# A change to a kernel

A Trainium2 kernel in raw Bass. Each change is traced through the code before it is run; then its result is given, and at the end why.

## The inputs

From the reference program:

~~~python
D_MODEL = 2048
BATCH = 1
SEQ = 256
DEPTH = 1
NSA_HEADS = 8
NSA_KV_HEADS = 2
NSA_GROUP = NSA_HEADS // NSA_KV_HEADS
HEAD_DIM = 128
NSA_DIM = NSA_HEADS * HEAD_DIM
NSA_KV_DIM = NSA_KV_HEADS * HEAD_DIM
CMP_BLOCK = 32
CMP_STRIDE = 16
SEL_BLOCK = 64
SEL_TOPK = 16
WINDOW = 512
WIN_Q_BLOCK = 128
SEL_Q_BLOCK = 64
ROPE_THETA = 10000.0
FORCE_SCORE = 1e9
DN_HEADS = 8
DN_HEAD_DIM = 128
DN_DIM = DN_HEADS * DN_HEAD_DIM
DN_CHUNK = 64
CONV_K = 4
D_FF = -(-(8 * D_MODEL) // (3 * 256)) * 256
NORM_EPS = 1e-6
NEG_INF = -1e30
IN_SPLITS = (NSA_DIM, 6 * NSA_KV_DIM, 3 * NSA_HEADS, 3 * DN_DIM, DN_DIM, DN_HEADS, DN_HEADS, 2 * D_MODEL)
N_IN = sum(IN_SPLITS)
D_MIX = D_MODEL
RWKV_HEAD = 64
RWKV_WIDTH = D_MIX // 2
RWKV_HEADS = RWKV_WIDTH // RWKV_HEAD
DECAY_LORA = 64
AAA_LORA = 64
GATE_LORA = 160
GN_EPS = 64e-5
QK_NOPE = 128
QK_ROPE = 64
V_HEAD = 128
MLA_WIDTH = D_MIX - RWKV_WIDTH
MLA_HEADS = MLA_WIDTH // V_HEAD
Q_LORA = 512
KV_LORA = 512
Q_BLOCK = 128
CONV_W = 3
def setup_inputs(seed=0):
    out = dict(first_inputs(seed))
    for name, value in second_inputs(seed + 1).items():
        if name != "x":
            out[name + "_2"] = value
    return out
def setup_inputs(seed=0):
    import zlib
    import numpy as np
    out = dict(_drawn_inputs(seed))
    spreads = {}
    factors = {'norm1_w': 3.36,
     'dn_norm_w': 6.308,
     'cmp_pe_k': 8.0,
     'cmp_pe_v': 8.0,
     'norm2_w': 3.164,
     'rwkv_w2_2': 30.72,
     'rwkv_k_k_2': 13.705,
     'rwkv_gn_w_2': 10.665,
     'rwkv_gn_b_2': 29.752,
     'mla_q_norm_g_2': 8.0,
     'mla_kv_norm_g_2': 5.349,
     'ffn_conv_b_2': 18.685,
     'rwkv_k_a_2': 2.95,
     'ffn_norm_g_2': 4.994}
    for name, (base, spread) in spreads.items():
        noise = np.random.default_rng([zlib.crc32(name.encode()), seed]).standard_normal(out[name].shape)
        drawn = base * np.exp(spread * noise) if base else spread * noise
        out[name] = jnp.asarray(drawn.astype(out[name].dtype))
    for name, factor in factors.items():
        out[name] = (out[name] * factor).astype(out[name].dtype)
    return out
~~~

## The kernel

This version passes the check below. Parts that the changes do not touch are left out, as marked.

~~~python
import itertools
from contextlib import ExitStack
import numpy as np
import concourse.bass as bass
from concourse import mybir
F32 = mybir.dt.float32
F32R = mybir.dt.float32r
I32 = mybir.dt.int32
ALU = mybir.AluOpType
ACT = mybir.ActivationFunctionType
AX = mybir.AxisListType
MUL, ADD, SUB, MAX = ALU.mult, ALU.add, ALU.subtract, ALU.max
SEQ = 256
DM = 2048
BLK = 1024
# ... lines 16 to 26 left out
STREAMS = 2
OUT = [[0, 1, 2, 3], [8, 9, 10, 11, 12, 13, 14, 15, 4, 5, 6, 7]]
FIRST = [(0, 2), (2, 2), (4, 4), (8, 4), (12, 4)]
LAG = {"PE": 0.23, "DVE": 0.12, "ACT": 0.14, "POOL": 0.12}
# ... lines 31 to 33 left out
INVERSE = [("blk", ("DVE", 2.17), ("PE", 0.25)), ("inv0", ("DVE", 3.75))] \
    + [(f"inv{lev}{x}", ("PE", 0.5), ("DVE", {"3a": 0.45, "3b": 0.7, "4b": 1.1, "5b": 0.95}.get(f"{lev}{x}", 0.28)))
       for lev in range(3, 7) for x in "ab"]
GATES = [("tr", ("PE", 0.57), ("ACT", 0.25)), ("act", ("ACT", 0.26, "exp"), ("DVE", 1.1)), ("exp", ("ACT", 1.83)), ("sp", ("DVE", 1.6)),
         ("cs", ("PE", 0.42), ("ACT", 0.15), ("DVE", 0.1)), ("kdf", ("ACT", 0.15, "exp"))]
DELTA = [("tanh", ("ACT", 1.4, "exp")), ("silu", ("DVE", 1.8)), ("sq", ("ACT", 0.96)), ("ss", ("PE", 1.75), ("ACT", 1.05, "sqrt")),
         ("rec0", ("DVE", 3.27)), ("rec1", ("DVE", 3.27)), ("nrm", ("DVE", 2.8)), ("gb", ("PE", 0.87), ("ACT", 0.52, "exp"), ("DVE", 1.2)),
         ("ge", ("ACT", 2.35, "exp")), ("kk", ("PE", 1.75), ("DVE", 1.63)), ("lt", ("PE", 0.45), ("+POOL", 2.2), ("ACT", 0.5)),
         ("vk", ("PE", 0.67), ("ACT", 0.5), ("DVE", 0.95))] + INVERSE \
# ... lines 43 to 49 stand in the diff
    + [("G0", ("PE", 0.44), ("ACT", 0.2)), ("sa0", ("PE", 0.44), ("ACT", 0.24)), ("o0", ("PE", 1.32), ("ACT", 0.18), ("DVE", 0.27)),
       ("G1", ("PE", 0.66), ("ACT", 0.2)), ("sa1", ("PE", 0.44), ("ACT", 0.24)), ("o1", ("PE", 1.08), ("ACT", 0.2)),
       ("mean", ("PE", 0.43), ("ACT", 0.32)), ("var", ("PE", 0.43), ("ACT", 0.37, "sqrt")), ("fin", ("DVE", 2.12), ("+POOL", 2.6))]
ROPE1 = (("DVE", 2.9),)
# ... lines 54 to 62 stand in the diff
def layout():
    at, out = 0, {}
    for name, n in [
        ("ones", 128), ("norm1", 16), ("eps", 1), ("ident", 128), ("bones", 128), ("centre", 128), ("SU", 128), ("utri", 128), ("MC", 4 * 64), ("B8", 128), ("E8", 8),
        ("zero", 128), ("causal", 128), ("causalT", 128),
        ("head", 2), ("R2", 128), ("cos1", 256), ("sin1", 256), ("inv2", 1), ("cmpmask", 32), ("anyv", 2),
        ("eps128", 1), ("eps64", 1), ("zc", 1), ("halfpi", 1),
        ("norm2", 16), ("normf", 16), ("attn_g", 16), ("ffn_g", 16), ("final_g", 16),
        ("conv", 4 * 24), ("a_log", 8), ("dt_bias", 8), ("dn_norm", 1), ("pe_k", 32), ("pe_v", 32),
        ("w2k", 128), ("w2v", 128), ("mu", 27), ("w0", 8), ("a0", 8), ("k_k", 8), ("k_a", 8), ("r_k", 8),
# ... lines 73 to 85 left out
class Count:
    def __init__(self, sem, known):
        self.sem, self.known, self.n, self.at = sem, known, 0, {}
    def inc(self, *name):
        self.n += 1
        if name:
            assert name not in self.at, name
            self.at[name] = self.n
        return 1
    def after(self, *name):
        return 1 if self.known is None else self.known[name]
    def also(self, *name):
        assert name not in self.at, name
        self.at[name] = self.n
# ... lines 100 to 103 left out
        self.ap, self.n, self.at = ap, n, 0
    def take(self, *dims):
        size = 1
        for d in dims:
            size *= d
        a = self.ap[:, self.at:self.at + size]
        self.at += size
        assert self.at <= self.n, (self.at, self.n)
        return a if len(dims) == 1 else shaped(a, *dims)
class Unit:
    def __init__(self, kind, key, name, kt, bank):
        self.kind, self.key, self.name, self.kt, self.bank = kind, key, name, kt, bank
# ... lines 116 to 145 left out
def plan(banks):
# ... lines 147 to 149 left out
    def rows(kind, key, name, kt, cl, k0=0):
        u = p.unit(kind, key, name, kt)
        per = BLK // len(cl)
# ... lines 153 to 246 left out
    uq = [list(range(192 * h, 192 * h + 128)) for h in range(8)]
# ... lines 248 to 274 left out
    def take(self, c=None, *name):
        b = self.banks[self.n % len(self.banks)]
        self.n += 1
        before = self.freed.get(b)
        self.freed[b] = (c, name)
        return b, before
# ... lines 281 to 292 left out
    for at in itertools.chain(main, [1e9]):
# ... lines 294 to 302 left out
    free, at, given = {e: 0.0 for e in engines}, {e: 0 for e in engines}, {}
# ... lines 304 to 313 left out
        for n, (_, _, needs) in enumerate(steps):
# ... lines 315 to 353 left out
        n, t, of = chain[s]
# ... lines 355 to 388 left out
        assert best is not None, [(e, main[e][at[e]]) for e in engines if at[e] < len(main[e])]
# ... lines 390 to 403 left out
        name, parts, _ = sides[s][n]
# ... lines 405 to 420 left out
def build(nc, known=None):
# ... lines 422 to 433 left out
    for _, _, kt, cl in blocks:
# ... lines 435 to 437 left out
    with ctx:
# ... lines 439 to 474 left out
        ps = [ctx.enter_context(nc.psum_tensor(f"ps{i}", [128, 512], F32)) for i in range(8)]
# ... lines 476 to 487 left out
        ape, aact, adve = count("s_mla_pe"), count("s_mla_act"), count("s_mla_dve")
        s_cst, s_c0, s_pos, s_out, s_lw = sem("s_cst"), sem("s_c0"), sem("s_pos"), sem("s_out"), sem("s_lw")
# ... lines 490 to 505 left out
        def C(name, a=0, b=None):
            at, n = cols[name]
            return cst[:, at + a:at + (n if b is None else b)]
# ... lines 509 to 526 left out
        ar.at = at0
# ... lines 528 to 548 left out
        ar.at = mark1
# ... lines 550 to 557 left out
        ar.at = mark1 + 64 * SEQ
# ... lines 559 to 562 left out
        ar.at = (ar.at + 31) // 16 * 16
        sqs, acc = ar.take(2, 512), ar.take(512)
        ar.at = mark1
        lw0 = ar.take(1024)
        lw12 = yT_[:, 8 * SEQ:16 * SEQ]
        lw = [lw0, lw12[:, 0:1024], lw12[:, 1024:2048]]
        cos_at = u_at + ar.at
        cos2, sin2 = ar.take(SEQ), ar.take(SEQ)
        lh = ar.take(4, SEQ)
        posi = sb("posi", SEQ, I32, at=u_at + ar.at)
        lat_at = u_at + ar.at
        cqT, ckvT, kpe = ar.take(4, SEQ), ar.take(4, SEQ), ar.take(2, SEQ)
# ... lines 575 to 578 left out
        for _ in range(STREAMS):
            w = {}
            w["raw"] = [ar.take(3, 257) for _ in range(2)]
            a0 = ar.at
# ... lines 583 to 604 left out
        qn, qp, kn = flat[:, 0:8, :], flat[:, 8:12, :], flat[:, 16:24, :]
# ... lines 606 to 611 left out
        def need(key, *more):
            return [("data", index[key])] + list(more)
# ... lines 614 to 629 left out
        for name, first, count_, branches in (("nsa", [("nsa", len(sides["nsa"]))], 12, 3),
# ... lines 631 to 633 left out
            for t in range(count_):
# ... lines 635 to 638 left out
                for n_, *x in turn(16 if small else 128 * (i + 1), 1 if name == "nsa" else 2, last):
# ... lines 640 to 642 left out
                    if n_ == "t" and n:
                        needs.append(turns_[name, "o", n - 1])
                    if n_ == "o" and name == "nsa":
                        needs += [turns_[name, "t", t - 1], turns_[name, "t", t - 2]] + need(("vw",))
                    if n_ == "o" and name == "mla":
                        needs += need(("uv", 3)) + [(f"rw{r}", (8 // STREAMS - 1) * len(RECUR) + 1) for r in range(STREAMS)]
                    side.append((n_, x, needs))
                    turns_[name, "o" if n_ == "o" else "t", n if n_ == "o" else t] = (f"{name}{t % 2}", len(side))
        sides["lora"] = [("lora1", [("DVE", 3.3), ("ACT", 0.85, "exp")], need(("lora", 2))), ("lora2", [("DVE", 1.0)], [])]
        sides["trig"] = [("cast", [("DVE", 0.31)], need(("rw", 2, 0))), ("sin0", [("DVE", 1.25)], []), ("sin1", [("DVE", 1.8), ("ACT", 0.32, "sin")], []),
                         ("cos0", [("DVE", 0.9)], []), ("cos1", [("DVE", 1.92), ("ACT", 0.32, "sin")], [])]
        sides["xs"] = [("xs", [("DVE", 0.8)], need(("rw", 7, 2))) for _ in range(8)]
        sides["mx"] = [("mix", [("POOL", 3.1)], need(("rw", q, j))) for q in range(8) for j in range(3)]
        for s in range(STREAMS):
            of = {"lw": [("lora", 2)], "fin": [("mla", 4)]}
            sides[f"rw{s}"] = [(n, x, [("mx", 3 * q + 3)] if n == "dec" else of.get(n, []) if n != "fin" or q >= 4 else [])
# ... lines 659 to 665 stand in the diff
                 units[index[("q", 7)]].first(): [("gates", 1)],
                 mark["uq"]: [("mla", 4)]}
        halves_at = {}
        for x, block_, t, of in (("up0", 0, 0, turns_["nsa", "o", 3]), ("up1", 0, 8, ("dn", len(sides["dn"]))),
                                 ("out1", 1, 8, turns_["mla", "o", 3])):
            for j in range(4):
                halves_at[mark[x] - 4 + j] = [(block_, t + 2 * j, [of])]
        for x, t, of in (("uv", 0, [("rw0", 2 * len(RECUR) + taken), ("rw1", len(RECUR))]),
                         ("uv", 2, [("rw0", 2 * len(RECUR)), ("rw1", 2 * len(RECUR)), ("mla", 7)]),
                         ("out1", 4, [(f"rw{s}", 3 * len(RECUR) + 1) for s in range(STREAMS)]),
                         ("out1", 6, [(f"rw{s}", 4 * len(RECUR)) for s in range(STREAMS)])):
            halves_at.setdefault(mark[x] + {0: 0, 2: 1, 4: -1, 6: 0}[t], []).append((1, t, of))
# ... lines 678 to 695 left out
        before = {}
# ... lines 697 to 699 left out
        for m, (name, _, kt, cl) in enumerate(blocks):
# ... lines 701 to 809 left out
        def _(e):
            def mm(out, l, r, start, stop):
                return e.matmul(out, l, r, start=start, stop=stop)
# ... lines 813 to 961 left out
                mm(ps[3][:, 16:32], ones, g16, True, True).then_inc(gpe.sem, gpe.inc("sums"))
# ... lines 963 to 995 left out
                def take(c, *name):
                    b, before = rota.take(c, *name)
                    if before is not None:
                        e.wait_ge(before[0].sem, before[0].after(*before[1]))
                    return b
# ... lines 1001 to 1024 left out
                    i.then_inc(dpe.sem, dpe.inc("kk", g))
# ... lines 1026 to 1085 left out
                        .then_inc(dpe.sem, dpe.inc("on", g))
# ... lines 1087 to 1106 left out
            def nsa(s):
                take = turns(Rota([3 + s]))
                S_ = Sb[s]
                for turn in range(s, 12, 2):
# ... lines 1111 to 1113 left out
                    kT, nk = (None, ksT, kwT)[br], (16, 128 * (i + 1), 128 * (i + 1))[br]
# ... lines 1115 to 1119 left out
                    per = 4 if br == 0 else 512 // nk
# ... lines 1121 to 1148 left out
            def rwkv(s):
                w = ws[s]
                pc, ac, vc_, qc = rpe[s], ract[s], rdve[s], rpool[s]
                take = turns(Rota([3 + 2 * s, 4 + 2 * s]))
                AR, Bt, Kt = w["AR"], w["B"], w["K"]
                P1, P2, Vp, SAp, G, Br, Kr, S = [w[n] for n in ("P1", "P2", "Vp", "SAp", "G", "Br", "Kr", "S")]
                X, XT, Y = w["X"], w["XT"], w["Y"]
                E, F, yc = w["E"], w["rk"], w["X"].rearrange("p a b -> p (a b)")[:, 0:256]
                sq = w["X"].rearrange("p a b -> p (a b)")[:, 256:512]
                for q in range(s, 8, STREAMS):
                    pcs = slice(128 * q, 128 * q + 128)
                    v = raw_of(q)[:, 2, 1:257]
                    b = take(ac, "a", q)
# ... lines 1162 to 1169 stand in the diff
                    yield "lw"
                    b = take(ac, "rk", q)
                    e.wait_ge(ac.sem, ac.after("kk", q))
                    mm(ps[b][:, 0:256], bones, E, True, True).then_inc(pc.sem, pc.inc("kk", q))
                    yield "kk"
                    b = take(vc_, "bon", q)
                    e.wait_ge(qc.sem, qc.after("rk", q))
                    mm(ps[b][:, 0:256], bones, F, True, True).then_inc(pc.sem, pc.inc("rk", q))
                    yield "rk"
                    b = take(ac, "kr", q)
                    e.wait_ge(vc_.sem, vc_.after("ab", q))
                    tr(ps[b][:, 0:128], v[:, 0:128])
                    tr(ps[b][:, 128:256], v[:, 128:256])
                    mm(ps[b][:, 256:384], Bt[:, 0:128], ident, True, True)
                    mm(ps[b][:, 384:512], Kt[:, 0:128], ident, True, True).then_inc(pc.sem, pc.inc("rows", q))
                    yield "rows"
                    for x, src in ((1, Bt), (2, Kt)):
                        bs = [take(vc_, "p", x, h, q) for h in range(2)]
                        for c in range(2):
                            for h in range(2):
                                hr_ = slice(64 * h, 64 * h + 64)
                                t = mm(ps[bs[h]][:, 256 * c:256 * c + 256], src[hr_, 128 * c:128 * c + 128],
                                       AR[hr_, c, :, :].rearrange("p a b -> p (a b)"), True, True)
                        t.then_inc(pc.sem, pc.inc("p", x, q))
# ... lines 1194 to 1196 left out
                    e.wait_ge(ac.sem, ac.after("kr", q))
                    for c in range(2):
                        b = take(ac, "G", c, q)
                        if c == 1:
                            e.wait_ge(vc_.sem, vc_.after("S", q))
# ... lines 1202 to 1205 left out
                        t.then_inc(pc.sem, pc.inc("G", c, q))
                        yield f"G{c}"
                        b = take(ac, "sa", c, q)
                        e.wait_ge(ac.sem, ac.after("G", c, q))
# ... lines 1210 to 1212 left out
                        t.then_inc(pc.sem, pc.inc("sa", c, q))
                        yield f"sa{c}"
                        b = take(ac, "yc", c, q)
                        e.wait_ge(ac.sem, ac.after("sa", c, q))
# ... lines 1217 to 1222 left out
                        t.then_inc(pc.sem, pc.inc("o", c, q))
                        if c == 0:
# ... lines 1225 to 1228 left out
                            t.then_inc(pc.sem, pc.inc("S", q))
                        yield f"o{c}"
                    b = take(vc_, "yr", q)
                    e.wait_ge(ac.sem, ac.after("yc", 1, q))
                    mm(ps[b][:, 0:256], C("centre"), yc, True, True).then_inc(pc.sem, pc.inc("mean", q))
                    yield "mean"
                    b = take(ac, "rs", q)
                    e.wait_ge(ac.sem, ac.after("sq", q))
                    mm(ps[b][:, 0:256], bones, sq, True, True).then_inc(pc.sem, pc.inc("var", q))
                    yield "var"
            def mla_first():
# ... lines 1240 to 1243 left out
                for c in range(2):
                    b = take(aact, "rs", c)
                    e.wait_ge(adve.sem, adve.after("sq", c))
# ... lines 1247 to 1250 left out
                e.wait_ge(mact.sem, mact.after("free", index[("uq", 11)]))
# ... lines 1252 to 1254 left out
                e.wait_ge(ldve.sem, ldve.after("kpe"))
                rope(kpe[:, 0:1, :], 2, 1)
                yield "rk"
            def mla(s):
                take = turns(Rota([(7, 2)[s]]))
                for n in range(s, 4, 2):
                    a, i = n // 2, s
                    nk = 128 * (i + 1)
                    S = shaped(Sm[s][:, 0:4 * nk], 4, nk)
                    per = 512 // nk
                    if n == s:
                        e.wait_ge(adve.sem, adve.after("kpe"))
                        e.wait_ge(mact.sem, mact.after("free", index[("uk", 7)]))
                    for a0 in range(0, 4, per):
                        b = take(adve, "s", n, a0)
                        o = shaped(ps[b][:, :], per, nk)
# ... lines 1271 to 1277 stand in the diff
                        b = take(aact, "pt", n, j)
                        e.wait_ge(adve.sem, adve.after("p", n))
                        for h in range(4):
                            t = tr(ps[b][:, 128 * h:128 * h + 128], S[:, h, 128 * j:128 * j + 128])
                        t.then_inc(ape.sem, ape.inc("t", n, j))
                        yield "t"
                    b = take(aact, "o", n)
                    if n == s:
# ... lines 1286 to 1298 left out
        def _(e):
            def copy(out, i, scale=1.0):
                return e.activation(out, i, ACT.Copy, scale=scale)
            def taken_in(tag, t):
                if tag == "final_g":
                    copy(flat[:, t, :], xT[:, t, :], scale=C(tag, t, t + 1)).then_inc(mact.sem, mact.inc("hh", tag, t))
                else:
                    copy(hh[:, t, :], xT[:, t, :], scale=C(tag, t, t + 1)).then_inc(mact.sem, mact.inc("hh", tag, t))
                if tag in ("norm2", "ffn_g") and t < 12:
                    copy(aside[:, t, :], xT[:, t, :], scale=C(tag, t, t + 1)).then_inc(mact.sem, mact.inc("aside", tag, t))
# ... lines 1309 to 1320 left out
            def high_of_y(block_, t):
# ... lines 1322 to 1326 left out
                else:
# ... lines 1328 to 1331 left out
                    elif t == 2:
                        e.wait_ge(adve.sem, adve.after("kpe"))
                    else:
                        for s in range(STREAMS):
                            e.wait_ge(rpe[s].sem, rpe[s].after("lw", 6 + s))
                copy(split_tiles(y_high[block_][t], 2), yT[:, t:t + 2, :]).then_inc(mact.sem, mact.inc("yh", block_, t))
            def evac0(u):
# ... lines 1339 to 1356 left out
                if u.kind == "uv":
                    a = key[0]
                    copy(vm[:, :, 256 * a:256 * a + 256], shaped(ps[u.bank][:, :], 2, SEQ)).then_inc(mact.sem, mact.inc("free", u.i))
                    return
                if u.kind in ("cmpkc", "cmpvc"):
                    if u.kind == "cmpvc":
                        e.wait_ge(npe.sem, npe.after("x", "kc"))
                    copy(hidT[0:33, :], ps[u.bank][0:33, 0:128]).then_inc(mact.sem, mact.inc("free", u.i))
# ... lines 1365 to 1394 left out
                elif u.kind == "rw":
                    q, j = key
                    if q >= 2 * STREAMS:
                        e.wait_ge(rpe[q % STREAMS].sem, rpe[q % STREAMS].after("rows", q - 2 * STREAMS))
# ... lines 1399 to 1402 left out
                copy(place_of(u), src).then_inc(mact.sem, mact.inc("free" if one_half(u) else "half", u.i))
# ... lines 1404 to 1497 left out
                e.activation(sp2, sp2, ACT.Exp).then_inc(gact.sem, gact.inc("exp"))
                e.activation(ea, C("a_log"), ACT.Exp).then_inc(gact.sem, gact.inc("ea"))
                e.wait_ge(gact.sem, gact.after("exp"))
# ... lines 1501 to 1503 left out
                e.wait_ge(gpe.sem, gpe.after("sums"))
# ... lines 1505 to 1510 left out
            def deltanet():
# ... lines 1512 to 1515 left out
                for g in range(4):
                    if g:
                        e.wait_ge(dpe.sem, dpe.after("on", g - 1))
                        e.wait_ge(ddve.sem, ddve.after("y", g - 1))
                    e.wait_ge(cdve.sem, cdve.after("conv", 2, g))
                    e.activation(tm, cv, ACT.Tanh, scale=0.5).then_inc(dact.sem, dact.inc("tanh", g))
                    yield "tanh"
                    e.wait_ge(ddve.sem, ddve.after("silu", g))
                    e.activation(tm[:, 0:4, :], cv[:, 0:4, :], ACT.Square, scale=0.5).then_inc(dact.sem, dact.inc("sq", g))
                    yield "sq"
                    for s in range(2):
                        b, _ = rota.take()
                        e.wait_ge(dpe.sem, dpe.after("ss", s, g))
                        e.activation(tm[:, 2 * s:2 * s + 2, :], shaped(ps[b][:, :], 2, SEQ), ACT.Sqrt,
                                     scale=(128.0, 1.0)[s], bias=C(("eps128", "eps")[s]))\
# ... lines 1531 to 1547 left out
                    copy(LTm, shaped(ps[b][:, :], 4, 128)).then_inc(dact.sem, dact.inc("lt", g))
# ... lines 1549 to 1551 left out
                    copy(Vr, shaped(ps[b][:, :], 4, 128)).then_inc(dact.sem, dact.inc("vr", g))
# ... lines 1553 to 1559 left out
                    copy(vn[:, :, 0, :], shaped(ps[b][:, 0:256], 2, 128)).then_inc(dact.sem, dact.inc("vn0", g))
# ... lines 1561 to 1563 left out
                    copy(Sd, shaped(ps[b][:, 0:256], 2, 128)).then_inc(dact.sem, dact.inc("sd", g))
# ... lines 1565 to 1568 left out
                    copy(vn[:, :, 1, :], shaped(ps[b][:, 0:256], 2, 128)).then_inc(dact.sem, dact.inc("vn1", g))
# ... lines 1570 to 1572 left out
                    e.activation(tm[:, 4:6, :], zr[g % 2], ACT.Tanh, scale=0.5).then_inc(dact.sem, dact.inc("z", g))
# ... lines 1574 to 1576 left out
                    copy(tm[:, 0:2, :], shaped(ps[b][:, :], 2, SEQ)).then_inc(dact.sem, dact.inc("oc", g))
                    yield "o"
                    b, _ = rota.take()
                    e.wait_ge(dpe.sem, dpe.after("on", g))
# ... lines 1581 to 1583 left out
            def nsa_first():
                def compress(key, is_k):
# ... lines 1586 to 1590 left out
                    if is_k:
                        copy(kc, ps[3][:, 0:32], scale=0.5).then_inc(nact.sem, nact.inc("c", key))
# ... lines 1593 to 1598 left out
            def nsa(s):
                for turn in range(s, 12, 2):
                    n, br = turn // 3, turn % 3
                    kv, i = n // 2, n % 2
                    nk = (16, 128 * (i + 1), 128 * (i + 1))[br]
# ... lines 1604 to 1620 left out
            def lora():
                e.wait_ge(ldve.sem, ldve.after("head1"))
                e.activation(lh[:, 0, :], lh[:, 0, :], ACT.Tanh).then_inc(lact.sem, lact.inc("w"))
                e.activation(lh[:, 1:3, :], lh[:, 1:3, :], ACT.Tanh, scale=0.5).then_inc(lact.sem, lact.inc("g"))
# ... lines 1625 to 1632 left out
            def rwkv(s):
                w = ws[s]
                pc, ac, vc_, qc = rpe[s], ract[s], rdve[s], rpool[s]
                rota = Rota([3 + 2 * s, 4 + 2 * s])
                Vp, SAp, G, Br, Kr = [w[n] for n in ("Vp", "SAp", "G", "Br", "Kr")]
                LD, A, E, KK, Cc, F = [w[n] for n in ("LD", "A", "E", "KK", "C", "F")]
                yc, sq = [w["X"].rearrange("p a b -> p (a b)")[:, a:a + 256] for a in (0, 256)]
                rs = w["XT"].rearrange("p a b -> p (a b)")[:, 0:256]
                ec = 0.5 * float(np.exp(-0.5))
                for q in range(s, 8, STREAMS):
                    k = raw_of(q)[:, 1, 1:257]
                    b, _ = rota.take()
                    if q > s:
                        e.wait_ge(pc.sem, pc.after("var", q - STREAMS))
                        e.wait_ge(vc_.sem, vc_.after("yr", q - STREAMS))
                    else:
                        e.wait_ge(ldve.sem, ldve.after("k_a"))
                    e.wait_ge(pc.sem, pc.after("lw", q))
                    e.activation(LD, ps[b][:, 0:256], ACT.Tanh, scale=0.5, bias=C("w0", q, q + 1)).then_inc(ac.sem, ac.inc("ld", q))
                    e.activation(A, ps[b][:, 256:512], ACT.Tanh, scale=0.5, bias=C("a0", q, q + 1)).then_inc(ac.sem, ac.inc("a", q))
                    b, _ = rota.take()
                    e.wait_ge(pc.sem, pc.after("lg", q))
                    if q > s:
                        e.wait_ge(qc.sem, qc.after("y", q - STREAMS))
                    copy(w["g"], ps[b][:, 0:256]).then_inc(ac.sem, ac.inc("g", q))
                    yield "lw"
                    e.wait_ge(xpool.sem, xpool.after("mix", q))
                    e.activation(E, k, ACT.Square, scale=C("k_k", q, q + 1)).then_inc(ac.sem, ac.inc("kk", q))
                    copy(KK, k, scale=C("k_k", q, q + 1)).then_inc(ac.sem, ac.inc("kk1", q))
                    yield "dec"
                    b, _ = rota.take()
                    e.wait_ge(pc.sem, pc.after("kk", q))
                    e.activation(E, ps[b][:, 0:256], ACT.Sqrt).then_inc(ac.sem, ac.inc("rk", q))
                    yield "kk"
                    rota.take()
                    e.wait_ge(vc_.sem, vc_.after("em2", q))
                    e.activation(F, LD, ACT.Exp, scale=-ec).then_inc(ac.sem, ac.inc("f", q))
                    e.activation(Cc, E, ACT.Exp, scale=-ec).then_inc(ac.sem, ac.inc("c", q))
                    e.wait_ge(ac.sem, ac.after("f", q))
                    e.activation(LD, E, ACT.Exp, scale=ec).then_inc(ac.sem, ac.inc("x", q))
                    e.activation(w["em"][:, 3:4], w["em"][:, 2:3], ACT.Exp, scale=-ec).then_inc(ac.sem, ac.inc("em3", q))
                    yield "exp"
                    b, _ = rota.take()
                    e.wait_ge(pc.sem, pc.after("rows", q))
                    for h in range(2):
                        copy(Vp[:, :, h, 64 * h:64 * h + 64], shaped(ps[b][:, 0:256], 2, 128)[:, :, 64 * h:64 * h + 64])\
                            .then_inc(ac.sem, ac.inc("vp", h, q))
                    copy(Br, ps[b][:, 256:384]).then_inc(ac.sem, ac.inc("br", q))
                    copy(Kr, ps[b][:, 384:512]).then_inc(ac.sem, ac.inc("kr", q))
# ... lines 1682 to 1684 left out
                    for c in range(2):
                        b, _ = rota.take()
                        e.wait_ge(pc.sem, pc.after("G", c, q))
                        copy(G, ps[b][:, 0:128]).then_inc(ac.sem, ac.inc("G", c, q))
                        yield f"G{c}"
                        b, _ = rota.take()
                        e.wait_ge(pc.sem, pc.after("sa", c, q))
                        if c:
                            e.wait_ge(pc.sem, pc.after("S", q))
                        for h in range(2):
                            hc = slice(64 * h, 64 * h + 64)
                            i = copy(SAp[:, h, hc], ps[b][:, hc], scale=-1.0)
                            i.then_inc(ac.sem, ac.inc("sa", c, q) if h else ac.inc())
                        yield f"sa{c}"
                        b, _ = rota.take()
                        e.wait_ge(pc.sem, pc.after("o", c, q))
                        copy(yc[:, 128 * c:128 * c + 128], ps[b][:, 0:128]).then_inc(ac.sem, ac.inc("yc", c, q))
# ... lines 1702 to 1705 left out
                    e.wait_ge(pc.sem, pc.after("mean", q))
                    e.activation(sq, ps[b][:, 0:256], ACT.Square).then_inc(ac.sem, ac.inc("sq", q))
                    yield "mean"
                    b, _ = rota.take()
                    e.wait_ge(pc.sem, pc.after("var", q))
                    e.activation(rs, ps[b][:, 0:256], ACT.Sqrt, scale=1.0 / 64, bias=C("eps64"))\
                        .then_inc(ac.sem, ac.inc("rs", q))
# ... lines 1713 to 1719 left out
            def mla(s):
                bank = (7, 2)[s]
                for n in range(s, 4, 2):
                    a, i = n // 2, s
                    nk = 128 * (i + 1)
                    S = shaped(Sm[s][:, 0:4 * nk], 4, nk)
                    e.wait_ge(adve.sem, adve.after("d", n))
                    e.activation(S, S, ACT.Exp).then_inc(aact.sem, aact.inc("e", n))
                    yield "sm1"
                    for j in range(i + 1):
# ... lines 1730 to 1732 left out
                        copy(PTm[j], shaped(ps[bank][:, :], 4, 128)).then_inc(aact.sem, aact.inc("pt", n, j))
                        yield "t"
                    e.wait_ge(ape.sem, ape.after("o", n))
                    if n == 0:
                        for r in range(STREAMS):
                            e.wait_ge(rpe[r].sem, rpe[r].after("lg", 8 - STREAMS + r))
# ... lines 1739 to 1745 left out
        def _(e):
# ... lines 1747 to 1750 left out
            def ts1(out, a, s1, op0):
                return e.tensor_scalar(out, a, s1, None, op0)
# ... lines 1753 to 1924 left out
                e.wait_ge(gpe.sem, gpe.after("sums"))
# ... lines 1926 to 2040 left out
                    e.wait_ge(dpe.sem, dpe.after("kk", g))
# ... lines 2042 to 2047 left out
                    tt(At, shaped(ps[b][:, :], 4, 128), DT, MUL).then_inc(ddve.sem, ddve.inc("at", g))
# ... lines 2049 to 2146 left out
            def nsa(s):
                scale = 128 ** -0.5
                def less_max(S, nk, turn):
# ... lines 2150 to 2152 left out
                    tt(S, S, over(mxb[:, s, :], nk), SUB).then_inc(ndve.sem, ndve.inc("d", turn))
                def shares(S, nk, mult, turn):
# ... lines 2155 to 2161 left out
                    tt(S, S, over(smb[:, s, :], nk), MUL).then_inc(ndve.sem, ndve.inc("p", turn))
                for turn in range(s, 12, 2):
# ... lines 2164 to 2166 left out
                    nk = (16, 128 * (i + 1), 128 * (i + 1))[br]
                    S = shaped(Sb[s][:, 0:4 * nk], 4, nk)
                    per = 4 if br == 0 else 512 // nk
# ... lines 2170 to 2192 left out
            def trig():
# ... lines 2194 to 2198 left out
                ts1(a, a, C("inv2"), MUL).then_inc(ldve.sem, ldve.inc("angle"))
                e.wait_ge(ldve.sem, ldve.last())
                for name, dst, shift_ in (("sin", sin2, 0.0), ("cos", cos2, float(np.float32(np.pi / 2)))):
                    ts(n, a, 1.0 / (2 * np.pi), shift_ / (2 * np.pi), MUL, ADD).then_inc(ldve.sem, ldve.inc())
                    e.wait_ge(ldve.sem, ldve.last())
                    ts1(n, n, 12582912.0, ADD).then_inc(ldve.sem, ldve.inc())
                    e.wait_ge(ldve.sem, ldve.last())
                    ts1(n, n, 12582912.0, SUB).then_inc(ldve.sem, ldve.inc("turns", name))
# ... lines 2207 to 2215 left out
                    if shift_:
                        ts1(dst, dst, shift_, ADD).then_inc(ldve.sem, ldve.inc())
# ... lines 2218 to 2220 left out
            def lora():
                e.wait_ge(mpool.sem, mpool.after("sc", index[("lora", 2)]))
                for j in range(3):
                    tt(lh[:, j, :], lraw[:, j, 0:256], lraw[:, j, 1:257], SUB).then_inc(ldve.sem, ldve.inc())
# ... lines 2225 to 2229 left out
                ts1(lh[:, 3, :], lh[:, 0, :], C("head", 1, 2), MUL).then_inc(ldve.sem, ldve.inc("head1"))
                for name in ("w0", "a0", "k_a"):
                    ts1(C(name), C(name), 0.5, MUL).then_inc(ldve.sem, ldve.inc("k_a") if name == "k_a" else ldve.inc())
                for a in (0, 64):
                    e.tensor_copy(kpe[a:a + 64, 0, :], lraw[64:128, 2, 1:257]).then_inc(ldve.sem, ldve.inc("kpe") if a else ldve.inc())
                yield "lora1"
                e.wait_ge(lact.sem, lact.after("g"))
                ts(lh[:, 1:3, :], lh[:, 1:3, :], 0.5, 0.5, MUL, ADD).then_inc(ldve.sem, ldve.inc())
                ts1(lh[:, 0, :], lh[:, 0, :], C("head", 0, 1), MUL).then_inc(ldve.sem, ldve.inc("lora"))
                yield "lora2"
            def rwkv(s):
                w = ws[s]
                pc, ac, vc_, qc = rpe[s], ract[s], rdve[s], rpool[s]
                rota = Rota([3 + 2 * s, 4 + 2 * s])
                bon = w["bon"]
                LD, Cc, E, KK, A, F = [w[n] for n in ("LD", "C", "E", "KK", "A", "F")]
                AR, Bt, Kt, P1, P2, S = [w[n] for n in ("AR", "B", "K", "P1", "P2", "S")]
                X, XT, Y, em = [w[n] for n in ("X", "XT", "Y", "em")]
                yc, rs = X.rearrange("p a b -> p (a b)")[:, 0:256], XT.rearrange("p a b -> p (a b)")[:, 0:256]
                for q in range(s, 8, STREAMS):
                    r, k, v = [raw_of(q)[:, j, 1:257] for j in range(3)]
                    rota.take()
                    rota.take()
                    e.wait_ge(ac.sem, ac.after("a", q))
                    for c in range(2):
                        cs = slice(128 * c, 128 * c + 128)
                        e.tensor_tensor_scan(Cc[:, cs], LD[:, cs], ones, 0.0, ADD, ADD).then_inc(vc_.sem, vc_.inc())
                    yield "dec"
                    rota.take()
                    e.wait_ge(ac.sem, ac.after("rk", q))
                    ts1(E, E, 1e-12, MAX).then_inc(vc_.sem, vc_.inc())
                    e.wait_ge(vc_.sem, vc_.last())
                    e.reciprocal(E, E).then_inc(vc_.sem, vc_.inc())
                    e.wait_ge(vc_.sem, vc_.last())
                    tt(KK, KK, E, MUL).then_inc(vc_.sem, vc_.inc("nrm", q))
                    for c in range(2):
                        ts1(em[:, c:c + 1], Cc[:, 128 * c + 127:128 * c + 128], 0.5, MUL).then_inc(vc_.sem, vc_.inc())
                    e.wait_ge(vc_.sem, vc_.last())
                    e.wait_ge(qc.sem, qc.after("ka", q))
                    stt(A, A, 1.0, KK, ADD, MUL).then_inc(vc_.sem, vc_.inc())
                    yield "nrm"
                    for c in range(2):
                        cs = slice(128 * c, 128 * c + 128)
                        ts1(E[:, cs], Cc[:, cs], em[:, c:c + 1], SUB).then_inc(vc_.sem, vc_.inc())
                    e.wait_ge(vc_.sem, vc_.last())
                    stt(LD, E, -1.0, LD, ADD, SUB).then_inc(vc_.sem, vc_.inc())
                    tt(em[:, 2:3], em[:, 0:1], em[:, 1:2], ADD).then_inc(vc_.sem, vc_.inc("em2", q))
                    yield "em"
                    b, _ = rota.take()
                    e.wait_ge(pc.sem, pc.after("rk", q))
                    if q > s:
                        e.wait_ge(qc.sem, qc.after("y", q - STREAMS))
                    tt(bon, ps[b][:, 0:256], v, MUL).then_inc(vc_.sem, vc_.inc("bon", q))
                    yield "rk"
                    e.wait_ge(qc.sem, qc.after("k", q))
                    e.wait_ge(ac.sem, ac.after("em3", q))
                    tt(AR[:, :, 0, :], shaped(KK, 2, 128), shaped(F, 2, 128), MUL).then_inc(vc_.sem, vc_.inc())
                    tt(AR[:, :, 1, :], shaped(r, 2, 128), shaped(Cc, 2, 128), MUL).then_inc(vc_.sem, vc_.inc())
                    stt(Bt, A, 0.5, LD, MUL, MUL).then_inc(vc_.sem, vc_.inc())
# ... lines 2289 to 2291 left out
                    for x, dst in ((1, P1), (2, P2)):
                        e.wait_ge(pc.sem, pc.after("p", x, q))
# ... lines 2294 to 2300 left out
                    for c in range(2):
# ... lines 2302 to 2304 left out
                        if c == 0:
                            b, _ = rota.take()
                            e.wait_ge(pc.sem, pc.after("S", q))
                            stt(S, ps[b][:, 0:128], em[:, 3:4], bones, MUL, MUL).then_inc(vc_.sem, vc_.inc("S", q))
# ... lines 2309 to 2311 left out
                    e.wait_ge(ac.sem, ac.after("rs", q))
# ... lines 2313 to 2318 left out
            def mla_first():
                def rope(buf, key, nt):
                    e.wait_ge(ape.sem, ape.after("rope", key))
                    tmp = rpt[:, 0:nt, :]
                    tt(tmp, shaped(ps[7][:, 0:nt * SEQ], nt, SEQ), rep(sin2, nt), MUL).then_inc(adve.sem, adve.inc("rope1", key))
                    tt(buf, buf, rep(cos2, nt), MUL).then_inc(adve.sem, adve.inc())
                    e.wait_ge(adve.sem, adve.last())
                    tt(buf, buf, tmp, ADD).then_inc(adve.sem, adve.inc())
                    e.wait_ge(adve.sem, adve.last())
                e.wait_ge(mpool.sem, mpool.after("sc", index[("lat", 7)]))
                for c, src, gain in ((0, cqT, "qn"), (1, ckvT, "kvn")):
                    if c:
                        e.wait_ge(ape.sem, ape.after("ss", 0))
                        e.wait_ge(adve.sem, adve.after("n", 0))
                    tt(yT[:, 4:8, :], src, src, MUL).then_inc(adve.sem, adve.inc("sq", c))
                    yield "lsq"
                    e.wait_ge(aact.sem, aact.after("rs", c))
                    r = yT[:, 4, :]
                    e.reciprocal(r, r).then_inc(adve.sem, adve.inc())
                    e.wait_ge(adve.sem, adve.last())
                    for k in range(4):
                        i = stt(src[:, k, :], src[:, k, :], C(gain, k, k + 1), r, MUL, MUL)
                        i.then_inc(adve.sem, adve.inc("n", c) if k == 3 else adve.inc())
                    yield "lat"
                e.wait_ge(lact.sem, lact.after("cos"))
                for a in range(2):
# ... lines 2345 to 2352 stand in the diff
                bank = (7, 2)[s]
                for n in range(s, 4, 2):
                    i = s
                    nk = 128 * (i + 1)
                    S = shaped(Sm[s][:, 0:4 * nk], 4, nk)
                    per = 512 // nk
                    m = C("causal") if i == 0 else cst[:, cols["zero"][0]:cols["zero"][0] + 256]
                    if n == 1:
# ... lines 2361 to 2363 left out
                    for a0 in range(0, 4, per):
                        e.wait_ge(ape.sem, ape.after("s", n, a0))
                        stt(S[:, a0:a0 + per, :], shaped(ps[bank][:, :], per, nk), scale, rep(m, per), MUL, ADD)\
                            .then_inc(adve.sem, adve.inc("s", n, a0))
                        if a0 + per == 4:
                            e.wait_ge(adve.sem, adve.last())
                            e.tensor_reduce(mxb2[:, s, :], S, AX.X, MAX).then_inc(adve.sem, adve.inc())
                            e.wait_ge(adve.sem, adve.last())
                            tt(S, S, over(mxb2[:, s, :], nk), SUB).then_inc(adve.sem, adve.inc("d", n))
                        yield "s"
                    e.wait_ge(aact.sem, aact.after("e", n))
                    e.tensor_reduce(smb2[:, s, :], S, AX.X, ADD).then_inc(adve.sem, adve.inc())
                    e.wait_ge(adve.sem, adve.last())
                    e.reciprocal(smb2[:, s, :], smb2[:, s, :]).then_inc(adve.sem, adve.inc())
                    e.wait_ge(adve.sem, adve.last())
                    tt(S, S, over(smb2[:, s, :], nk), MUL).then_inc(adve.sem, adve.inc("p", n))
# ... lines 2380 to 2384 left out
        def _(e):
# ... lines 2386 to 2460 left out
            def rwkv(s):
                w = ws[s]
                qc, vc_ = rpool[s], rdve[s]
                A, f, bon, G_ = w["A"], w["rk"], w["bon"], w["g"]
                for q in range(s, 8, STREAMS):
# ... lines 2466 to 2468 left out
                    if q > s:
                        e.wait_ge(rpe[s].sem, rpe[s].after("rk", q - STREAMS))
                    e.wait_ge(ract[s].sem, ract[s].after("a", q))
                    e.tensor_scalar(f, A, 1.0, V1("k_a"), SUB, MUL).then_inc(qc.sem, qc.inc("ka", q))
                    e.wait_ge(qc.sem, qc.last())
                    tt(f, f, k, MUL).then_inc(qc.sem, qc.inc())
                    e.wait_ge(qc.sem, qc.last())
                    e.wait_ge(ract[s].sem, ract[s].after("kk1", q))
                    tt(k, k, f, ADD).then_inc(qc.sem, qc.inc("k", q))
                    e.wait_ge(qc.sem, qc.last())
                    tt(f, r, k, MUL).then_inc(qc.sem, qc.inc())
                    e.wait_ge(qc.sem, qc.last())
                    e.tensor_scalar(f, f, V1("r_k"), None, MUL).then_inc(qc.sem, qc.inc("rk", q))
# ... lines 2482 to 2527 left out
        at, w = cols[name]
# ... lines 2529 to 2533 left out
    I, J = i[:, None], i[None, :]
# ... lines 2535 to 2589 left out
    _, known, _ = build(_bacc.Bacc("TRN2", target_bir_lowering=False, num_devices=1))
    specs, _, total = build(nc, known)
    w = np.empty(total, np.float32)
    at = 0
# ... lines 2594 to 2618 left out
~~~

## The check

Each version is built for the chip and then run in the instruction-level simulator with its race detector on. The run must end, and the outputs must be finite and agree with the reference within bounds. A version can fail by a data race, a semaphore race, a deadlock, NaN or inf, wrong values, a read of memory that it has not written, or a refusal by the build. The simulator fills memory that was never written with NaN and refuses most reads of bytes that still belong to an earlier tile.

## Change 1, to the kernel above

~~~diff
--- before.py
+++ after.py
@@ -43,7 +43,7 @@
     + [("r0", ("PE", 0.44), ("ACT", 0.28)), ("s", ("PE", 0.44), ("ACT", 0.28)), ("kgs", ("PE", 0.44), ("DVE", 0.9)),
        ("r1", ("PE", 0.44), ("ACT", 0.28)), ("z", ("+ACT", 0.55, "exp"), ("+DVE", 0.62)), ("o", ("PE", 1.34), ("ACT", 0.52), ("POOL", 1.1)),
        ("on", ("PE", 0.87), ("ACT", 0.6, "sqrt")), ("fin", ("DVE", 4.8))]
-RECUR = [("lw", ("PE", 1.75), ("ACT", 0.9, "exp")), ("dec", ("+DVE", 0.88), ("+POOL", 4.8), ("ACT", 0.62)),
+RECUR = [("lw", ("PE", 1.3), ("ACT", 0.9, "exp")), ("dec", ("+DVE", 0.88), ("+POOL", 4.8), ("ACT", 0.62)),
          ("kk", ("PE", 0.43), ("ACT", 0.32, "sqrt")), ("nrm", ("DVE", 3.0)), ("em", ("DVE", 1.2)), ("exp", ("ACT", 1.03, "exp")),
          ("rk", ("PE", 0.43), ("DVE", 0.34)), ("ar", ("DVE", 1.34)), ("rows", ("PE", 0.7), ("ACT", 0.65)),
          ("p1", ("PE", 1.07), ("DVE", 1.2)), ("p2", ("PE", 1.07), ("+DVE", 1.2))] + INVERSE \
@@ -54,9 +54,9 @@
 ROPE = (("PE", 0.87), ("DVE", 1.95))
 def turn(nk, products, last):
     small = nk < 128
-    out = [("s", ("PE", 0.86 * products), ("DVE", 0.6))] * (nk // 256)
+    out = [("s", ("PE", (0.86, 1.3)[products - 1]), ("DVE", 0.6))] * (nk // 256)
     dve = 0.75 if small else 0.5 + 0.0105 * nk
-    out.append(("s", ("PE", 0.86 * products), ("DVE", dve)))
+    out.append(("s", ("PE", (0.86, 1.3)[products - 1]), ("DVE", dve)))
     out += [("sm1", ("ACT", 0.2 if small else 0.1 + 0.0034 * nk, "exp")), ("sm2", ("DVE", 0.75 if small else 0.5 + 0.0094 * nk))]
     out += [("t", ("PE", 0.44), ("ACT", 0.5))] * (nk // 256) + [("t", ("PE", 0.44), ("ACT", 0.5))]
     return out + ([("o", ("PE", last), ("ACT", 0.52))] if last else [])
@@ -659,7 +659,7 @@
                                for q in range(s, 8, STREAMS) for n, *x in RECUR]
         lat = [("lsq", [("DVE", 1.15)]), ("lat", [("PE", 1.72), ("ACT", 0.4, "sqrt"), ("DVE", 3.36)])]
         sides["mla"] = [(n, x, need(("lat", 7))) for n, x in lat + lat] \
-            + [("rq0", ROPE, need(("uq", 11))), ("rq1", ROPE, []), ("rk", [("PE", 0.45), ("DVE", 2.74)], need(("uk", 7)))]
+            + [("rq0", ROPE, need(("uq", 11))), ("rq1", ROPE, []), ("rk", [("PE", 0.45), ("DVE", 1.3)], need(("uk", 7)))]
         taken = [n for n, *_ in RECUR].index("rows") + 1
         needs = {units[index[("cmpkc",)]].first(): [("nsa", nsa_names.index("Bkc") + 1)],
                  units[index[("cmpvc",)]].first(): [("nsa", nsa_names.index("Bvc") + 1)],
@@ -1162,8 +1162,8 @@
                     if q == s:
                         e.wait_ge(ldve.sem, ldve.after("lora"))
                         e.wait_ge(s_lw, 32)
-                    mm(ps[b][:, 0:256], lw[0][:, pcs], lh[:, 0, :], True, True)
-                    mm(ps[b][:, 256:512], lw[0][:, pcs], lh[:, 3, :], True, True).then_inc(pc.sem, pc.inc("lw", q))
+                    mm(ps[b][:, 0:256], lw[0][0:64, pcs], lh[0:64, 0, :], True, True)
+                    mm(ps[b][:, 256:512], lw[0][64:128, pcs], lh[64:128, 3, :], True, True).then_inc(pc.sem, pc.inc("lw", q))
                     b = take(ac, "g", q)
                     mm(ps[b][:, 0:256], lw[1][:, pcs], lh[:, 1, :], True, False)
                     mm(ps[b][:, 0:256], lw[2][:, pcs], lh[:, 2, :], False, True).then_inc(pc.sem, pc.inc("lg", q))
@@ -1271,7 +1271,10 @@
                         for h in range(a0, a0 + per):
                             x = 4 * a + h
                             mm(o[:, h - a0, :], qn[:, x, 128 * i:128 * i + 128], kn[:, x, 0:nk], True, False)
-                            t = mm(o[:, h - a0, :], qp[:, x // 2, 128 * i:128 * i + 128], kpe[:, x % 2, 0:nk], False, True)
+                        for h in range(a0, a0 + per):
+                            x = 4 * a + h
+                            r = slice(64 * (x % 2), 64 * (x % 2) + 64)
+                            t = mm(o[:, h - a0, :], qp[r, x // 2, 128 * i:128 * i + 128], kpe[r, 0, 0:nk], False, True)
                         t.then_inc(ape.sem, ape.inc("s", n, a0))
                         yield "s"
                     for j in range(i + 1):
@@ -2345,8 +2348,7 @@
                     rope(qp[:, 2 * a:2 * a + 2, :], a, 2)
                     yield f"rq{a}"
                 rope(kpe[:, 0:1, :], 2, 1)
-                ts1(kpe[:, 1, :], kpe[:, 0, :], C("head", 1, 2), MUL).then_inc(adve.sem, adve.inc())
-                ts1(kpe[:, 0, :], kpe[:, 0, :], C("head", 0, 1), MUL).then_inc(adve.sem, adve.inc("kpe"))
+                adve.also("kpe")
                 yield "rk"
             def mla(s):
                 scale = 192 ** -0.5
~~~

### Trace

1. The hunks, in order.
- Hunk 1: the `"lw"` PE cost in `RECUR` goes from 1.75 to 1.3. It feeds the planned interleaving only.
- Hunk 2: the PE cost of step `"s"` in `turn` becomes `(0.86, 1.3)[products - 1]`; only mla (`products` 2) changes, 1.72 to 1.3.
- Hunk 3: the DVE cost of `"rk"` in `sides["mla"]` goes from 2.74 to 1.3.
- Hunk 4: PE `rwkv`: the two `lw[0]` matmuls into `ps[b][:, 0:256]` and `ps[b][:, 256:512]` now contract over partitions 0:64 and 64:128 of `lw[0]` and `lh`. Bank `b` from `Rota([3 + 2 * s, 4 + 2 * s])`; semaphore `rpe[s]`, name `("lw", q)`.
- Hunk 5: PE `mla`: the loop over `h` is split. All `start=True` matmuls come first, then all `start=False` matmuls with slice `r` of `qp` and `kpe[r, 0, 0:nk]`. Banks 7 and 2; semaphore `ape`, name `("s", n, a0)`.
- Hunk 6: DVE `mla_first`: the two `ts1` masks on `kpe` go; `adve.also("kpe")` replaces `adve.inc("kpe")`.

2. Hunks 1 to 3. These numbers enter the cost tables from which the order of yielded steps on each engine is planned. No step name, `needs` entry or wait changes. The planner's lines are left out, so the new order cannot be formed from the printed code. A hazard from reordering stays a possibility only.

3. Hunk 6, the count. The DVE `rope` ends with `tt(buf, buf, tmp, ADD).then_inc(adve.sem, adve.inc())` and `e.wait_ge(adve.sem, adve.last())`. `also` sets `self.at["kpe"] = self.n` with no `yield` in between, so the value is that of the ADD, the last write of `kpe[:, 0, :]`. The waiters are PE `mla` (`if n == s: e.wait_ge(adve.sem, adve.after("kpe"))`) and ACT `high_of_y` at `t == 2`. Does either go too early? The ADD follows the read of `ps[7]` and the write of `tmp`, with a wait between them. The removed lines carried increments and no waits. Every later value comes from `known`, recomputed by the first `build`. The count holds.

4. Hunk 6, the data. `lora` writes `kpe[a:a + 64, 0, :]` for `a` in (0, 64) from `lraw[64:128, 2, 1:257]`, so both halves hold the same key. After rope the old code kept one half per slot through `C("head", 1, 2)` and `C("head", 0, 1)`. The new matmul reads `kpe[r, 0, ...]` with `r` 0:64 for even `x` and 64:128 for odd `x`. This matches if head column 0 selects rows 0:64; the values of `head` are left out. `kpe[:, 1, :]` is no longer written, and no printed line reads it any more.

5. Hunk 4, values and legality. `lh[:, 3, :]` is `lh[:, 0, :]` times head column 1; `lh[:, 0, :]` goes through Tanh and then head column 0. Cutting the contraction to the unmasked half leaves the product the same under the assumption of step 4. Both operands of each matmul start on the same partition, 0 or 64, which the Trainium skill, TensorE: Matmul & The Clock Gate, gives as legal row tile positions. The writers and the waits on `("lora",)` and `s_lw` are untouched.

6. Hunk 4, the bank. For `s = 0, q = 0`: the first `take` gives `b = 3`. The first matmul has K = 64 on PE rows 0 to 63 and writes all 128 partitions of `ps[3]`, columns 0:256. The next instruction on PE has K = 64 on rows 64 to 127 and writes all 128 partitions of `ps[3]`, columns 256:512. `ps[3]` is `[128, 512]` fp32, 2048 bytes per partition, one bank. Is anything between the two? The first carries no `then_inc` and no `wait_ge` separates them. Before the change both used the full array. Now they are two row tiles of one tiling mode. The Trainium skill, PSUM — Partial Sum Buffer, states that different row tiles cannot access one bank at the same time, that software must synchronise them, and that two such writes into one bank and quadrant raise the collision error from 4 fp32 columns upward. Here there are 256 columns each, in all four quadrants. Matmuls start and finish in program order, yet those on distinct row groups run concurrently, so order alone does not separate them. The passing `"p"` step avoids exactly this with `bs = [take(vc_, "p", x, h, q) for h in range(2)]`, one bank per row tile. The pair repeats for `s = 1, q = 1` (bank 5), for the middle trips, and for `q = 6` and 7. This is an unordered same-bank pair on every schedule.

7. Hunk 5, the bank. `s = 0, n = 0`: `nk = 128`, `per = 4`, bank 7, `o` is 4 × 128 columns. The second loop runs `x = 0, 1, 2, 3` with rows 0:64, 64:128, 0:64, 64:128, back to back into bank 7 with no wait. `s = 1, n = 1`: `nk = 256`, `per = 2`, bank 2; `a0 = 0` gives `x = 0, 1`, `a0 = 2` gives `x = 2, 3`. For `n = 3`, `x = 4` to 7 alternate likewise. The conflict of step 6 recurs in each group.

8. Hunk 5, accumulation. The same PSUM page says a matmul with the first flag clears the written-bits over the whole bank on the quadrants it writes, and that a matmul without it overwrites where the bit is clear. For `n = 0`: `h = 0` sets columns 0:128; `h = 1` clears them and sets 128:256; after `h = 3` only 384:512 is set. The second loop then overwrites columns 0:384 with the rope product alone; only `h = 3` accumulates. For `per = 2` the first head of each pair loses its `qn`·`kn` term. On a chip, three heads of four (`i = 0`) and one of two (`i = 1`) get wrong, finite scores. The old code closed each group before opening the next.

9. Order of meeting. The first `"lw"` step needs only `("lora", 2)`. The mla scores wait for `"kpe"` and `("free", index[("uk", 7)])`, and the mla `"o"` step needs the `rw` streams well advanced. The bank conflict of step 6 arises during the run, on the first `"lw"` or the first mla `"s"`, whichever is planned earlier.

10. Forecast. Two faults are certain on every schedule: the row-tile writes into one bank (steps 6 and 7) and the lost partial sums (step 8). The conflict is met first and should be reported as a PSUM bank race. Were it not flagged, the version would still be expected to fail. A pass is very unlikely.

Verdict before the run: it fails with a data race (chance of passing: 2 in 100).

### Result

The version failed with a data race.

~~~text
PsumBankConflict: PSUM bank conflict (core 0): PE WRITE(ps3) and the earlier PE WRITE(ps3) both use PSUM bank 3, partitions 0-31, and nothing orders them: the earlier instruction is PE instruction #11571 and engine PE is only synchronized with PE instructions through #11545. PSUM collision: two Tensor Engine matmuls from different row tiles (stationary operands at SBUF partitions 0 and 64, tiling mode 64x128) write the same PSUM bank quadrant (partitions 0-127 and 0-127) without ordering. The PE array runs different row tiles of one tiling mode concurrently; on trn2 this is NRT error 1004 (PSUM_COLLISION) at 4 or more fp32 columns per matmul and silently wrong sums at 1-2 columns.
Prior Instruction I-12834 :  PE Matmult wait:S[s_lw]>=32 out=[dt.float32@ps3_set:[[512, 128], [1, 256]]] in=[dt.float32@U_57_set+1792:[[22912, 64], [1, 256]], dt.float32@U_57_set+256:[[22912, 64], [1, 128]]] start_tensor_calc=True stop_tensor_calc=True tile_size=(64, 128) tile_position=(0, 0) 
Current Instruction I-12835 :  PE Matmult out=[dt.float32@ps3_set+256:[[512, 128], [1, 256]]] in=[dt.float32@U_57_set+1468928:[[22912, 64], [1, 256]], dt.float32@U_57_set+1466624:[[22912, 64], [1, 128]]] start_tensor_calc=True stop_tensor_calc=True tile_size=(64, 128) tile_position=(64, 0)  update:S[s_rw0_pe]++1
~~~

## Trying a fix

Step 6: both writes are the q = 0 `lw[0]` pair into `ps[3]`, tile positions (0, 0) and (64, 0), the first carrying the `s_lw` wait. Step 7's alternating mla row tiles and step 8's lost partial sums need mending too.

~~~diff
--- before.py
+++ after.py
@@ -1163,5 +1163,6 @@
                         e.wait_ge(ldve.sem, ldve.after("lora"))
                         e.wait_ge(s_lw, 32)
-                    mm(ps[b][:, 0:256], lw[0][0:64, pcs], lh[0:64, 0, :], True, True)
+                    mm(ps[b][:, 0:256], lw[0][0:64, pcs], lh[0:64, 0, :], True, True).then_inc(pc.sem, pc.inc())
+                    e.wait_ge(pc.sem, pc.last())
                     mm(ps[b][:, 256:512], lw[0][64:128, pcs], lh[64:128, 3, :], True, True).then_inc(pc.sem, pc.inc("lw", q))
                     b = take(ac, "g", q)
@@ -1269,12 +1270,13 @@
                         b = take(adve, "s", n, a0)
                         o = shaped(ps[b][:, :], per, nk)
-                        for h in range(a0, a0 + per):
-                            x = 4 * a + h
-                            mm(o[:, h - a0, :], qn[:, x, 128 * i:128 * i + 128], kn[:, x, 0:nk], True, False)
-                        for h in range(a0, a0 + per):
-                            x = 4 * a + h
-                            r = slice(64 * (x % 2), 64 * (x % 2) + 64)
-                            t = mm(o[:, h - a0, :], qp[r, x // 2, 128 * i:128 * i + 128], kpe[r, 0, 0:nk], False, True)
-                        t.then_inc(ape.sem, ape.inc("s", n, a0))
+                        for half in range(2):
+                            if half:
+                                e.wait_ge(ape.sem, ape.last())
+                            r = slice(64 * half, 64 * half + 64)
+                            for h in range(a0 + half, a0 + per, 2):
+                                x = 4 * a + h
+                                mm(o[:, h - a0, :], qn[:, x, 128 * i:128 * i + 128], kn[:, x, 0:nk], True, False)
+                                t = mm(o[:, h - a0, :], qp[r, x // 2, 128 * i:128 * i + 128], kpe[r, 0, 0:nk], False, True)
+                            t.then_inc(ape.sem, ape.inc("s", n, a0) if half else ape.inc())
                         yield "s"
                     for j in range(i + 1):
~~~

Each change of row tile within a bank now follows a completed increment, and each head closes its sum before another starts. The named increments stay last in their steps, so consumers still wait for all columns; `known` recounts the added ones. Risks are the left-out body of `last`, an unseen rule between full-array and row-tile matmuls in one bank, the left-out values of `head`, and a hazard from the planned order. None looks likely. Chance of passing: 85 in 100.

The patched version passed the check.

The pass confirms that the waits on `pc.last()` and `ape.last()`, with start-then-accumulate pairs per head, satisfy the check; the patched version was not run on a chip. The patch cures the fault and keeps the narrowed slices and `adve.also("kpe")`. It gives up the overlap of the row tiles in each bank. One bank per row tile, as in the `"p"` step, would also have removed the conflict, but `Rota([(7, 2)[s]])` gives each mla stream a single bank. The mla hunk was not tested alone, so its need is not proven by a run.

## Why change 1 failed

Different row tiles of one tiling mode may not write one PSUM bank and quadrant without synchronisation, even at disjoint columns. The rule comes from the message and the Trainium skill, PSUM — Partial Sum Buffer. Before the change both `lw[0]` matmuls used all 128 rows, one tile, so program order protected them.

A chip would be harmed: the skill and the message both give error 1004 from 4 fp32 columns, and each matmul writes 256.

The trace in hindsight. Step 6 decided it. The result settles the doubt of step 9: the conflict was reported on the first `"lw"`, not on an mla `"s"`. Steps 4 and 5 rested on the left-out values of `head`; the patched version keeps the half slices on `lw[0]`, `lh`, `qp` and `kpe`, and its pass bears both out. It also bears out the count of step 3. Step 2 rested on the left-out planner; the pass shows no hazard in the order planned for the patched version. The faults of steps 7 and 8 were never reached by a run: the race stopped the check first, and the patch removed them together with it.

To carry over. When a change cuts a matmul's contraction to a partition slice such as 0:64 or 64:128, check whether a neighbouring matmul from the other slice writes the same PSUM bank and quadrant with no wait between; disjoint columns do not separate them.
